# A change to a kernel

A Trainium2 kernel in raw Bass. Each change is traced through the code before it is run; then its result is given, and at the end why.

## The inputs

From the reference program:

~~~python
D_MODEL = 1024
BATCH = 1
SEQ = 256
DEPTH = 1
DA_HEADS = 4
DA_HEAD_DIM = 64
DA_WIDTH = DA_HEADS * 2 * DA_HEAD_DIM
SB_HEADS = 8
SB_HEAD_DIM = 64
SB_WIDTH = SB_HEADS * SB_HEAD_DIM
ROPE_THETA = 10000.0
Q_BLOCK = 128
IN_SIZES = (DA_WIDTH, DA_WIDTH, DA_WIDTH, SB_WIDTH, SB_WIDTH, SB_WIDTH, D_MODEL, D_MODEL)
IN_WIDTH = 3 * DA_WIDTH + 3 * SB_WIDTH + 2 * D_MODEL
N_EXPERTS = 32
TOP_K = 4
D_FF = D_MODEL
SWIGLU_LIMIT = 7.0
SWIGLU_ALPHA = 1.702
MOE_BLOCK = 256
NORM_EPS = 1e-5
kernel_name = "hybrid_diffattn_stickbreak_moe"
_drawn_inputs = setup_inputs
def setup_inputs(seed: int = 0) -> dict:
    key = jax.random.key(seed)
    ks = jax.random.split(key, 24)
    f32 = jnp.float32
    L, D, E, F = DEPTH, D_MODEL, N_EXPERTS, D_FF
    def nrm(k, shape, scale):
        return jax.random.normal(k, shape, f32) * scale
    return {
        "x": nrm(ks[0], (BATCH, SEQ, D), 1.0),
        "norm_mix_g": 1.0 + nrm(ks[1], (L, D), 0.01),
        "w_in": nrm(ks[2], (L, D, IN_WIDTH), D ** -0.5),
        "lambda_q1": nrm(ks[3], (L, DA_HEAD_DIM), 0.1),
        "lambda_k1": nrm(ks[4], (L, DA_HEAD_DIM), 0.1),
        "lambda_q2": nrm(ks[5], (L, DA_HEAD_DIM), 0.1),
        "lambda_k2": nrm(ks[6], (L, DA_HEAD_DIM), 0.1),
        "da_subln_g": 1.0 + nrm(ks[7], (L, 2 * DA_HEAD_DIM), 0.01),
        "w_da_out": nrm(ks[8], (L, DA_WIDTH, D), DA_WIDTH ** -0.5),
        "w_sb_out": nrm(ks[9], (L, SB_WIDTH, D), SB_WIDTH ** -0.5),
        "w_o": nrm(ks[10], (L, D, D), D ** -0.5),
        "norm_ffn_g": 1.0 + nrm(ks[11], (L, D), 0.01),
        "w_router": nrm(ks[12], (L, D, E), D ** -0.5),
        "b_router": nrm(ks[13], (L, E), 0.01),
        "w_gate": nrm(ks[14], (L, E, D, F), D ** -0.5),
        "b_gate": nrm(ks[15], (L, E, F), 0.01),
        "w_up": nrm(ks[16], (L, E, D, F), D ** -0.5),
        "b_up": nrm(ks[17], (L, E, F), 0.01),
        "w_down": nrm(ks[18], (L, E, F, D), F ** -0.5),
        "b_down": nrm(ks[19], (L, E, D), 0.01),
        "norm_final_g": 1.0 + nrm(ks[20], (D,), 0.01),
    }
def setup_inputs(seed=0):
    import zlib
    import numpy as np
    out = dict(_drawn_inputs(seed))
    spreads = {}
    factors = {'lambda_q2': 25.781,
     'da_subln_g': 3.667,
     'b_gate': 21.592,
     'b_up': 31.649,
     'b_down': 51.857,
     'norm_final_g': 200.0,
     'norm_ffn_g': 3.603,
     'b_router': 2.703}
    for name, (base, spread) in spreads.items():
        noise = np.random.default_rng([zlib.crc32(name.encode()), seed]).standard_normal(out[name].shape)
        drawn = base * np.exp(spread * noise) if base else spread * noise
        out[name] = __import__('jax').numpy.asarray(drawn.astype(out[name].dtype))
    for name, factor in factors.items():
        out[name] = (out[name] * factor).astype(out[name].dtype)
    return out
~~~

## The kernel

This version passes the check below. Parts that the changes do not touch are left out, as marked.

~~~python
from contextlib import ExitStack
import numpy as np
import concourse.bass as bass
import concourse.mybir as mybir
from concourse.alu_op_type import AluOpType as ALU
F32 = mybir.dt.float32
BF16 = mybir.dt.bfloat16
I32 = mybir.dt.int32
ACT = mybir.ActivationFunctionType
AX = mybir.AxisListType
P = 128
T = 256
NT = T // P
D = 1024
KC = D // P
# ... lines 16 to 18 left out
W512 = 512
E = 32
FF = 1024
TOP_K = 4
SLOTS = T // 4
ROUNDS = T // SLOTS
PAIRS = E // 2
PAIRS_PER_ITER = 2
ITERS = PAIRS // PAIRS_PER_ITER
SLOTS_AT_ALL = 12
SLOT_COLS = 4096
HEAD_LOADS = 14
LOADS_PER_PAIR = 12
# ... lines 32 to 36 left out
FIRST_COLS = T + W512
# ... lines 38 to 53 left out
def constants():
# ... lines 55 to 64 left out
    c[:, C_IOTA:C_IOTA + SLOTS] = 1.0 + np.arange(SLOTS)[None, :]
# ... lines 66 to 70 left out
    def __init__(self, engine, semaphore, base=0):
        self.engine, self.semaphore, self.base, self.n = engine, semaphore, base, 0
# ... lines 73 to 79 left out
HEAD_SLOT = {1: 1, 2: 2, 3: 3, 4: 4, 5: 5, 6: 6, 7: 7, 8: 1, 9: 2, 10: 3, 11: 5, 12: 4, 13: 6}
# ... lines 81 to 87 left out
STEP_COLS = {QA: 0, KA: 512, VA: 1024, QB: 1536, KB: 2048, VB: 2560, GA0: 3072, GA1: 3584, GB0: 4096, GB1: 4608}
DVE_STEPS_PER_ITER = 6
SC_PER_PAIR = 4
SC_AHEAD = SC_PER_PAIR - 1
SLOT_OF = [7, 1, 8, 0, 2, 9, 3, 5, 10, 4, 6, 11]
assert sorted(SLOT_OF) == list(range(SLOTS_AT_ALL))
# ... lines 94 to 99 stand in the diff
    with ctx:
        def sb(name, cols, dt=F32):
            return ctx.enter_context(nc.sbuf_tensor(name, [P, cols], dt))
        def sem(name):
            return ctx.enter_context(nc.semaphore(name))
        ring = sb("ring", SLOTS_AT_ALL * SLOT_COLS)
        def whole(s):
            at = SLOT_OF.index(s)
            return ring[:, at * SLOT_COLS:(at + 1) * SLOT_COLS]
        def unit(m):
            return ring[:, 2 * m * SLOT_COLS:2 * (m + 1) * SLOT_COLS]
        def slot(s, rows, cols):
            return whole(s).rearrange("p (c n) -> p c n", c=rows)
        x_t = sb("x", NT * D)
        xT_r = sb("xT", D)
        g_r = sb("g", D)
        r_va = sb("region_va", D)
        def carve(region, start, cols):
            return region[:, start:start + cols]
        r_kv = carve(whole(8), 0, 2048)
        cst2 = carve(whole(8), 2048, C_KEEP - C_SEED)
        lam_in = carve(whole(8), 2048 + C_KEEP - C_SEED, 256)
        rope_t = carve(whole(8), 2304 + C_KEEP - C_SEED, 2 * T)
        r_w = carve(whole(9), 0, 4 * (BLOCKS + SEG))
        r_wt = carve(whole(9), 4 * (BLOCKS + SEG), 768)
        r_qa = carve(whole(10), 0, 2048)
        r_ka = carve(whole(10), 2048, 1024)
        r_o = carve(whole(10), 3072, 1024)
        r_a1 = carve(whole(11), 0, 2048)
        r_a2 = carve(whole(11), 2048, 2048)
        r_ob = xT_r[:, :]
        r_tb = g_r[:, :]
        ident = sb("ident", P)[:, :]
        iota = sb("iota", SLOTS)[:, :]
# ... lines 134 to 136 left out
        g_ffn = sb("g_ffn", KC)
        g_sub = sb("g_sub", 1)
        br = sb("br", E)
        bias3 = sb("bias3", 2 * D, BF16)[:, :].rearrange("p (w n) -> p w n", w=2)
# ... lines 141 to 143 left out
        first = ring[:, SLOT_OF.index(10) * SLOT_COLS:SLOT_OF.index(10) * SLOT_COLS + KC + KC * FIRST_COLS]
# ... lines 145 to 164 left out
        g_s = o_s = g_r[:, :]
# ... lines 166 to 169 left out
        xT = xT_r[:, :].rearrange("p (c s) -> p c s", c=KC)
# ... lines 171 to 206 left out
        hTm = r_va[:, :].rearrange("p (c s) -> p c s", c=KC)
# ... lines 208 to 238 left out
        sel_r, gs_r, gT_r = sb("sel", NT * P), sb("gs", NT * P), sb("g_T", NT * P)
        s_sel = sel_r[:, :].rearrange("p (a s) -> p a s", a=NT)
        gs = gs_r[:, :].rearrange("p (a s) -> p a s", a=NT)
        g_T = gT_r[:, :]
        wr3 = gT_r[:, :].rearrange("p (c e) -> p c e", c=KC)
# ... lines 244 to 257 left out
        def bank(b, n=1):
            return ps[:, b * W512:(b + n) * W512]
        def seven_bank(k, g):
            return bank(seven_banks(k)[g])[:, 0:T].rearrange("p (f t) -> p f t", f=2)
        def pair_bank(q):
            return 2 * (q % 2)
        Y_B = 4
        slot_loaded = [sem(f"slot_loaded{s}") for s in range(SLOTS_AT_ALL)]
        unit_loaded = [sem(f"unit_loaded{m}") for m in range(UNITS)]
        third_even = sem("third_even")
# ... lines 268 to 277 stand in the diff
        ld_bd4, ld_gfin, ld_bias, ld_bias3 = sem("ld_bd4"), sem("ld_gfin"), sem("ld_bias"), sem("ld_bias3")
        stored = sem("stored")
        const_cast, zeroed = sem("const_cast"), sem("zeroed")
        dve_own, act_own = sem("dve_own"), sem("act_own")
        rstd_ready = sem("rstd_ready")
        squared, summed, sum_spread, rooted, hg_ready, h_ready = (sem(n) for n in (
# ... lines 284 to 301 left out
        rk_first, sel_first, gat_mid, xT_mid = sem("rk_first"), sem("sel_first"), sem("gat_mid"), sem("xT_mid")
# ... lines 303 to 306 left out
        sel_ready, oh_ready, gat_done, xT_ready, gat_first, xT_first = (sem(n) for n in (
            "sel_ready", "oh_ready", "gat_done", "xT_ready", "gat_first", "xT_first"))
        up_half = sem("up_half")
        g_clipped, gs_ready, gt_done, gt_ready, sig_ready, act_ready = (sem(n) for n in (
            "g_clipped", "gs_ready", "gt_done", "gt_ready", "sig_ready", "act_ready"))
        ht_done, hT_ready, down_done, o_ready, sc_done, y_added = (sem(n) for n in (
            "ht_done", "hT_ready", "down_done", "o_ready", "sc_done", "y_added"))
# ... lines 314 to 317 left out
        def rounds_after_first(engine, body, before=None, resume=None):
            engine.wait_ge(nr_ready, 1)
            rounds = engine.value_load(nr_i[0:1, 0:1], min_val=1, max_val=ROUNDS)
            with engine.If(rounds > 1):
                if resume:
                    resume()
                with engine.Fori(1, rounds) as r:
                    if before:
                        before(r)
                    with engine.Fori(0, ITERS) as i:
                        body(i, r * ITERS + i)
# ... lines 329 to 331 left out
        def _(sp_):
            def load_first():
                for c in range(KC):
                    lo = KC + c * FIRST_COLS if c else 0
                    hi = KC + (c + 1) * FIRST_COLS
                    sp_.dma_start(first[:, lo:hi], first_d[:, lo:hi]).then_inc(ld_first[c], 16)
            def small_loads():
                sp_.dma_start(cst2, const_d[:, C_SEED:C_KEEP]).then_inc(ld_const, 16)
                sp_.dma_start(rope_t, const_d[:, C_ROPE:C_ROPE + 2 * T]).then_inc(ld_const, 16)
                sp_.dma_start(iota, const_d[:, C_IOTA:C_IOTA + SLOTS]).then_inc(ld_const, 16)
# ... lines 342 to 348 left out
            def later_loads():
                sp_.dma_start(br[:, :], b_router[0].partition_broadcast(P)).then_inc(ld_router, 16)
                sp_.dma_start(wr3, w_router.rearrange("(c p) e -> p c e", c=KC)).then_inc(ld_router, 16)
# ... lines 352 to 357 left out
            for n in HEAD_ORDER:
# ... lines 359 to 361 left out
                    for a in range(NT):
                        sp_.dma_start(x3[:, a, :], x_d[a * P:(a + 1) * P, :]).then_inc(ld_x[a], 16)
                if n == 4:
                    sp_.wait_ge(step_done, QB + 1)
                if n == 8:
                    later_loads()
                if n in HEAD_BEFORE:
                    sp_.wait_ge(step_done, HEAD_BEFORE[n] + 1)
                sp_.dma_start(whole(HEAD_SLOT[n]), head_v[n - 1]).then_inc(slot_loaded[HEAD_SLOT[n]], 16)
            def load_half(row, p):
                m, odd = divmod(p, 2)
                cols = slice(odd * SLOT_COLS, (odd + 1) * SLOT_COLS)
                sp_.dma_start(whole(SLOT_OF[p]), experts_v[row][:, cols]
                              ).then_inc(unit_loaded[m] if odd else slot_loaded[SLOT_OF[p]], 16)
            def load_columns(row, p, lo, hi, loaded):
                at = (p % 2) * SLOT_COLS
                sp_.dma_start(whole(SLOT_OF[p])[:, lo:hi], experts_v[row][:, at + lo:at + hi]).then_inc(loaded, 16)
            def load_unit(row, m):
                sp_.dma_start(unit(m), experts_v[bass.ds(row, 1)].rearrange("k p n -> (k p) n")
                              ).then_inc(unit_loaded[m], 16)
            def load_last(row):
                p = LOADS_PER_PAIR - 1
                for c, loaded in enumerate((last_rows, unit_loaded[UNITS - 1])):
                    cols = slice(c * (SLOT_COLS // 2), (c + 1) * (SLOT_COLS // 2))
                    from_cols = slice((2 + c) * (SLOT_COLS // 2), (3 + c) * (SLOT_COLS // 2))
                    sp_.dma_start(whole(SLOT_OF[p])[:, cols], experts_v[row][:, from_cols]).then_inc(loaded, 16)
            def load_iteration(i, it, opening=False, closing=False):
                for q in range(PAIRS_PER_ITER):
                    if i is None and q == 0:
                        continue
# ... lines 392 to 398 stand in the diff
                        if n == PAIRS_PER_ITER and m == 0:
                            for p, loaded in enumerate((third_even, unit_loaded[0])):
                                sp_.wait_ge(load_used, n * LOADS_PER_PAIR + p + 1)
                                load_columns(row, p, 0, SLOT_COLS, loaded)
                            continue
                        for p in (2 * m, 2 * m + 1):
                            if i is None and p < HALVED:
                                sp_.wait_ge(first_rows_used, p + 2 if p else 1)
# ... lines 407 to 423 stand in the diff
            slot_free = {7: (step_done, GA1 + 1), 1: (step_done, GB0 + 1), 8: (da_read, HEADS), 0: (step_done, GB1 + 1),
                         2: (step_done, GB1 + 1), 9: (tro, 1), 3: (yb_done, 7), 5: (ya_done, 7),
                         10: (mix_ready, 4), 6: (wo_done, 5), 11: (wo_done, 8)}
            lower, upper = SLOT_OF.index(HEAD_SLOT[12]), SLOT_OF.index(HEAD_SLOT[13])
            for p in range(lower):
                sp_.wait_ge(*slot_free[SLOT_OF[p]])
                load_half(p // 2, p)
            sp_.wait_ge(mix_ready, 4)
            load_columns(UNITS - 1, LOADS_PER_PAIR - 1, SLOT_COLS // 2, SLOT_COLS, early_rows)
            sp_.wait_ge(*slot_free[HEAD_SLOT[13]])
            load_half(upper // 2, upper)
            sp_.wait_ge(wo_done, 6)
            load_columns(lower // 2, lower, 0, SLOT_COLS // 2, early_lower)
            sp_.wait_ge(wo_done, 8)
            load_columns(lower // 2, lower, SLOT_COLS // 2, SLOT_COLS,
                         unit_loaded[lower // 2] if lower % 2 else slot_loaded[HEAD_SLOT[12]])
            sp_.wait_ge(*slot_free[SLOT_OF[LOADS_PER_PAIR - 1]])
            load_columns(UNITS - 1, LOADS_PER_PAIR - 1, 0, SLOT_COLS // 2, unit_loaded[UNITS - 1])
            sp_.wait_ge(rt_done, 2)
            sp_.dma_start(bd4, b_down4).then_inc(ld_bd4, 16)
            load_iteration(None, 0)
            load_iteration(1, 1, opening=True)
            with sp_.Fori(2, ITERS - 1) as i:
                load_iteration(i, i)
            load_iteration(ITERS - 1, ITERS - 1, closing=True)
            rounds = rounds_after_first(sp_, load_iteration)
            sp_.wait_ge(ht_done, rounds * (2 * PAIRS))
            sp_.dma_start(gfin, norm_final_g.partition_broadcast(P)).then_inc(ld_gfin, 16)
            for a in range(NT):
                for half in range(2):
                    cols = slice(half * W512, (half + 1) * W512)
# ... lines 455 to 458 left out
        def _(pool):
# ... lines 460 to 478 left out
            for half in range(2):
                cols = slice(half * W512, (half + 1) * W512)
# ... lines 481 to 483 left out
        def _(act):
            own = Steps(act, act_own)
            act.dma_start(ident, const_d[:, C_ID:C_ID + P]).then_inc(ld_id, 16)
# ... lines 487 to 496 left out
            nc.scalar.activation(roots, bank(0)[:, 0:T], ACT.Sqrt, scale=1.0 / D, bias=eps).then_inc(rooted, 1)
# ... lines 498 to 625 left out
            nc.scalar.activation(std[:, 1:2], ssq[:, 1:2], ACT.Sqrt, scale=1.0 / D, bias=root_bias).then_inc(std2_ready, 1)
# ... lines 627 to 631 left out
            def expert_iteration(i, it):
                for q in range(PAIRS_PER_ITER):
                    n = it * PAIRS_PER_ITER + q
                    first, second = pair_bank(q), pair_bank(q + 1)
                    act.wait_ge(g_clipped, n + 1)
                    nc.scalar.activation(sg_s, g_s, ACT.Sigmoid, scale=ALPHA).then_inc(sig_ready, 1)
                    act.wait_ge(gt_done, n + 1)
                    nc.scalar.copy(g_T, bank(first)[:, 0:T]).then_inc(gt_ready, 1)
                    for b in range(2):
                        act.wait_ge(ht_done, n * 2 + b + 1)
                        nc.scalar.copy(hTm[:, 4 * b:4 * b + 4, :],
                                       bank(second + b).rearrange("p (c s) -> p c s", c=4)).then_inc(hT_ready, 1)
                    for b in range(2):
                        if b == 0:
                            act.wait_ge(down_done, n + 1)
                        else:
                            act.wait_ge(load_used, it * LOADS_PER_ITER + LOADS_PER_PAIR * (q + 2))
                        nc.scalar.copy(o_s[:, b * W512:(b + 1) * W512], bank(first + b)).then_inc(o_ready, 1)
# ... lines 650 to 670 left out
        def _(dve):
# ... lines 672 to 688 left out
            dve.wait_ge(hg_ready, KC)
# ... lines 690 to 722 left out
            def block_sums(k):
                i = SEVEN[k]
                (b11, b12), (b21, b22) = blocks_of(i)
                dve.wait_ge(slot_loaded[HEAD_SLOT[i]], 16 * head_turn(i))
# ... lines 727 to 866 left out
            dve.wait_ge(slot_loaded[HEAD_SLOT[10]], 16 * 2)
# ... lines 868 to 919 left out
            dve.wait_ge(slot_loaded[HEAD_SLOT[11]], 16 * 2)
            nc.vector.tensor_tensor(d12, d12, d11, ALU.subtract).then_inc(half_sums, 1)
            for half in range(2):
                dve.wait_ge(slot_loaded[HEAD_SLOT[12 + half]], 16 * 2)
# ... lines 924 to 948 left out
            def gate_stick(tokens, features):
                own.settle()
                to = corner(sgb, tokens, features)
                return nc.vector.tensor_tensor(to, corner(mixT, tokens, features), to, ALU.mult)
            def mix(tokens, features):
                to = corner(mixT, tokens, features)
# ... lines 955 to 957 left out
                nc.vector.tensor_tensor(to, to, corner(sgb, tokens, features), ALU.add).then_inc(mix_ready, 1)
# ... lines 959 to 1057 left out
            def one_hot(q, pair):
# ... lines 1059 to 1061 left out
                last.then_inc(oh_ready, 1)
# ... lines 1063 to 1135 left out
            last.then_inc(sel_ready, 1)
            rank(1, bank(4)[:, E:2 * E])
            def select(pair):
                for a in range(NT):
                    last = select_tokens(pair, a)
                last.then_inc(sel_ready, 1)
            def gathered(n_value, banks):
                for b in range(2):
                    dve.wait_ge(gat_done, n_value * 2 - 1 + b)
                    nc.vector.tensor_tensor(xT[:, 4 * b:4 * b + 4, :],
                                            bank(banks + b).rearrange("p (c s) -> p c s", c=4),
                                            g_ffn[:, 4 * b:4 * b + 4].unsqueeze(2).to_broadcast([P, 4, P]),
                                            ALU.mult).then_inc(xT_ready, 1)
# ... lines 1149 to 1184 left out
            def expert_iteration(i, it, closing=False):
                steps = Steps(dve, dve_own, it * DVE_STEPS_PER_ITER + base)
                for q in range(PAIRS_PER_ITER):
                    n = it * PAIRS_PER_ITER + q
                    pair = i * PAIRS_PER_ITER + q
                    first, second = pair_bank(q), pair_bank(q + 1)
                    dve.wait_ge(load_used, it * LOADS_PER_ITER + LOADS_PER_PAIR * (q + 1) + 4)
                    nc.vector.tensor_scalar(g_s, bank(first, 2), LIMIT, None, ALU.min).then_inc(g_clipped, 1)
                    for k in range(2):
                        for a in range(NT):
                            last = nc.vector.tensor_scalar(gs[:, a, k * SLOTS:(k + 1) * SLOTS], iota,
                                                           rkx[:, a, bass.ds(pair * 2 + k, 1)],
                                                           gx[:, a, bass.ds(pair * 2 + k, 1)], ALU.is_equal, ALU.mult)
                    last.then_inc(gs_ready, 1)
                    select(pair + 1)
                    one_hot((q + 1) % 2, pair + 1)
                    dve.wait_ge(sig_ready, n + 1)
                    steps.step(nc.vector.tensor_tensor(g_s, g_s, sg_s, ALU.mult))
                    steps.settle()
                    for half in range(2):
                        cols = slice(half * W512, (half + 1) * W512)
                        if half == 0:
                            dve.wait_ge(up_half, n + 1)
                        else:
                            dve.wait_ge(load_used, it * LOADS_PER_ITER + LOADS_PER_PAIR * (q + 1) + 8)
                        steps.step(nc.vector.tensor_scalar(u_s[:, cols], bank(second + half), LIMIT, -LIMIT, ALU.min,
                                                           ALU.max))
                        steps.settle()
                        nc.vector.scalar_tensor_tensor(out=g_s[:, cols], in0=u_s[:, cols], scalar=1.0, in1=g_s[:, cols],
                                                       op0=ALU.add, op1=ALU.mult).then_inc(act_ready, 1)
                    if not (closing and q == PAIRS_PER_ITER - 1):
                        gathered(n + 2, first)
                assert steps.n == DVE_STEPS_PER_ITER
            dve.wait_ge(sc_done, SC_AHEAD)
# ... lines 1219 to 1221 left out
            def next_round(r):
                nc.vector.tensor_scalar(rkx, rkx, -float(SLOTS), None, ALU.add).then_inc(rank_moved, 1)
# ... lines 1224 to 1227 left out
            def add_experts(a):
                for half in range(2):
                    cols = slice(half * W512, (half + 1) * W512)
                    dve.wait_ge(sc_done, rounds * (SC_PER_PAIR * PAIRS) + 2 * a + half)
# ... lines 1232 to 1253 left out
        def _(pe):
            mm = nc.tensor.matmul
            def wait_slot(n):
                pe.wait_ge(slot_loaded[HEAD_SLOT[n]], 16 * head_turn(n))
# ... lines 1258 to 1308 left out
            def spread_sum():
                pe.wait_ge(zeroed, 1)
                pe.wait_ge(summed, 1)
                mm(bank(0)[:, 0:T], ones, sums[0], start=True, stop=True).then_inc(sum_spread, 1)
# ... lines 1313 to 1321 left out
            def stick_scores(g):
                for hh in (0, 2):
# ... lines 1324 to 1326 left out
                    for c, rows, z in pair:
                        mm(z[:, T:BLOCKS], qbT[rows, c, P:T], kbT[rows, c, P:T], start=True, stop=True).then_inc(sb_z, 1)
# ... lines 1329 to 1395 left out
            def head_values(hd):
# ... lines 1397 to 1402 left out
                mm(o[:, P:T], w[:, T:BLOCKS], v[:, 1], start=True, stop=True).then_inc(da_o, 1)
# ... lines 1404 to 1516 left out
            def first_ranks(c):
                if c == 0:
                    pe.wait_ge(mask_ready, 1)
                    mm(bank(5)[:, 0:E], su_b[:, :], mask_b[:, 0, :], start=True, stop=True).then_inc(rk_first, 1)
# ... lines 1521 to 1529 left out
            def gather_first_tokens(part):
                b, chunks = GATHER_PARTS[part]
                for k, c in enumerate(chunks):
                    mm(bank(b)[:, k * P:(k + 1) * P], x3[:, 0, c * P:(c + 1) * P], s_sel[:, 0, :],
                       start=k == 0, stop=False, skip_group_check=True)
            def gather_second_tokens(part, done):
                b, chunks = GATHER_PARTS[part]
                for k, c in enumerate(chunks):
                    last = mm(bank(b)[:, k * P:(k + 1) * P], x3[:, 1, c * P:(c + 1) * P],
                              s_sel[:, 1, :], start=False, stop=True, skip_group_check=True)
                last.then_inc(done, 1)
            def first_bias(half):
                mm(bank(pair_bank(0) + half), oh[0][0:3 * E, :], bias3[0:3 * E, 0, half * W512:(half + 1) * W512],
                   start=True, stop=False, skip_group_check=True)
# ... lines 1544 to 1547 left out
            pe.wait_ge(oh_ready, 1)
            first_bias(1)
            pe.wait_ge(sel_first, 1)
            for part in range(3):
                gather_first_tokens(part)
            r = bank(4)
            pe.wait_ge(mask_ready, 2)
            mm(r[:, E:2 * E], one_b[:, :], mask_b[:, 0, :], start=True, stop=False).then_inc(load_used, LOADS_PER_PAIR)
            mm(r[:, E:2 * E], su_b[:, :], mask_b[:, 1, :], start=False, stop=True)
            mm(r[:, 2 * E:3 * E], one_b[:, :], mask_b[:, 0, :], start=True, stop=False)
            mm(r[:, 2 * E:3 * E], one_b[:, :], mask_b[:, 1, :], start=False, stop=True).then_inc(rk_done, 1)
            def gather(banks, chunks):
                for c in chunks:
                    for a in range(NT):
                        last = mm(bank(banks + c // 4)[:, (c % 4) * P:(c % 4 + 1) * P], x3[:, a, c * P:(c + 1) * P],
                                  s_sel[:, a, :], start=a == 0, stop=a == NT - 1)
                    if c % 4 == 3:
                        last.then_inc(gat_done, 1)
                return last
            def biases(n, which, banks):
                for half in range(2):
                    mm(bank(banks + half), oh[n % 2][0:3 * E, :], bias3[0:3 * E, which, half * W512:(half + 1) * W512],
                       start=True, stop=False, skip_group_check=True)
            first_bias(0)
            gather_first_tokens(3)
            pe.wait_ge(sel_ready, 1)
            for part in range(2):
                gather_second_tokens(part, gat_first)
            gather_second_tokens(2, gat_done)
            def spread_gates():
                pe.wait_ge(g4_ready, 1)
                nc.tensor.transpose(bank(5)[:, 0:P], gs_r[:, 0:P], ident).then_inc(g4_done, 1)
            def start_y():
                pe.wait_ge(gates_T_ready, 1)
                pe.wait_ge(ld_bd4, 16)
                for r in range(4):
# ... lines 1584 to 1718 stand in the diff
            rounds_after_first(pe, expert_iteration, resume=gather_again)
def rotary_columns():
    return np.arange(W512).reshape(2, 4, 2, HD // 2).transpose(0, 2, 1, 3).reshape(W512)
_PLAIN = ["lambda_q1", "lambda_k1", "lambda_q2", "lambda_k2", "da_subln_g"]
def by_partition(w, cols):
    return np.ascontiguousarray(w[:, cols].reshape(-1, P, cols.stop - cols.start).transpose(1, 0, 2)).reshape(P, -1)
def head_weights(a):
    out = np.empty((HEAD_LOADS, P, SLOT_COLS), np.float32)
    for n, step in enumerate(STEP_OF_SLOT):
        c0 = STEP_COLS[step]
        if step in (QA, KA):
            out[n] = by_partition(a["w_in"][:, c0 + rotary_columns()], slice(0, W512))
        elif step != QB:
            out[n] = by_partition(a["w_in"], slice(c0, c0 + W512))
    out[10] = by_partition(a["w_sb_out"], slice(0, D))
    out[11] = by_partition(a["w_da_out"], slice(0, D))
    for half in range(2):
        out[12 + half] = by_partition(a["w_o"], slice(half * W512, (half + 1) * W512))
    return out[1:].reshape((HEAD_LOADS - 1) * P, SLOT_COLS)
def first_operands(a):
    x_cols = by_partition(a["x"].reshape(T, D)[::-1].T, slice(0, T)).reshape(P, KC, T)
    w_cols = by_partition(a["w_in"], slice(STEP_COLS[QB], STEP_COLS[QB] + W512)).reshape(P, KC, W512)
    gains = a["norm_mix_g"].reshape(KC, P).T
    return np.concatenate([gains, np.concatenate([x_cols, w_cols], 2).reshape(P, KC * FIRST_COLS)], 1)
def expert_weights(a):
    out = np.empty((PAIRS, 3, 2, P, 4, 2, D), np.float32)
    for w, name in enumerate(("w_gate", "w_up", "w_down")):
        out[:, w] = a[name].reshape(PAIRS, 2, 2, 4, P, D).transpose(0, 2, 4, 3, 1, 5)
    return out.reshape(PAIRS * UNITS * P, 2 * SLOT_COLS)
def kernel(**inputs):
# ... lines 1749 to 1758 left out
    give("x", a["x"].reshape(T, D)[::-1])
# ... lines 1760 to 1777 left out
~~~

## The check

Each version is built for the chip and then run in the instruction-level simulator with its race detector on. The run must end, and the outputs must be finite and agree with the reference within bounds. A version can fail by a data race, a semaphore race, a deadlock, NaN or inf, wrong values, a read of memory that it has not written, or a refusal by the build. The simulator fills memory that was never written with NaN and refuses most reads of bytes that still belong to an earlier tile.

## Change 1, to the kernel above

~~~diff
--- before.py
+++ after.py
@@ -94,6 +94,9 @@
 UNITS = LOADS_PER_PAIR // 2
 START_FILL = 8
 HALVED = 5
+SECOND_PAIR_LOADS = [5, 4, 3, 2, 2, 2]
+def unit_count(n, m):
+    return (n + SECOND_PAIR_LOADS[m]) * 16
 def build(nc, x_d, first_d, lam_q1, lam_k1, lam_q2, lam_k2, subln_g, norm_ffn_g, w_router, b_router, b_gate, b_up,
           b_down4, norm_final_g, head_d, experts_d, const_d, out_d):
     ctx = ExitStack()
@@ -268,10 +271,9 @@
         ld_first, last_rows = [sem(f"ld_first{c}") for c in range(KC)], sem("last_rows")
         load_used = sem("load_used")
         early_rows, first_rows_used = sem("early_rows"), sem("first_rows_used")
-        early_lower, early_columns = sem("early_lower"), sem("early_columns")
+        early_lower = sem("early_lower")
         w_sums, m_sums, out_read = sem("w_sums"), sem("m_sums"), sem("out_read")
         half_sums, out_copied, blocks_used = sem("half_sums"), sem("out_copied"), sem("blocks_used")
-        early_half = [sem(f"early_half{p}") for p in range(HALVED)]
         ld_x = [sem(f"ld_x{a}") for a in range(NT)]
         ld_id, ld_const, ld_const2 = sem("ld_id"), sem("ld_const"), sem("ld_const2")
         ld_vectors, ld_router = sem("ld_vectors"), sem("ld_router")
@@ -392,7 +394,7 @@
                     n = it * PAIRS_PER_ITER + q
                     for m in range(UNITS):
                         row = ((0 if i is None else i) * PAIRS_PER_ITER + q) * UNITS + m
-                        if not (closing or i is None or (opening and n == PAIRS_PER_ITER and m == 0)):
+                        if not (closing and q or i is None or (opening and n == PAIRS_PER_ITER and m == 0)):
                             sp_.wait_ge(load_used, n * LOADS_PER_PAIR + 2 * m + 2)
                             load_unit(row, m)
                             continue
@@ -407,17 +409,18 @@
                                 if p == 0:
                                     to, from_ = (r[:, 0:2 * D].rearrange("p (k n) -> p k n", k=2)
                                                  for r in (whole(SLOT_OF[p]), experts_v[row]))
-                                    sp_.dma_start(to[:, :, 0:W512], from_[:, :, 0:W512]).then_inc(early_columns, 16)
+                                    sp_.dma_start(to[:, :, 0:W512], from_[:, :, 0:W512]).then_inc(unit_loaded[m], 16)
                                     sp_.wait_ge(first_rows_used, 2)
-                                    sp_.dma_start(to[:, :, W512:D], from_[:, :, W512:D]).then_inc(early_half[p], 16)
+                                    sp_.dma_start(to[:, :, W512:D], from_[:, :, W512:D]).then_inc(unit_loaded[m], 16)
                                 else:
-                                    load_columns(row, p, 0, SLOT_COLS // 2, early_half[p])
+                                    load_columns(row, p, 0, SLOT_COLS // 2, unit_loaded[m])
                                 sp_.wait_ge(load_used, n * LOADS_PER_PAIR + p + 1)
-                                load_columns(row, p, SLOT_COLS // 2, SLOT_COLS,
-                                             unit_loaded[m] if p % 2 else slot_loaded[SLOT_OF[p]])
+                                load_columns(row, p, SLOT_COLS // 2, SLOT_COLS, unit_loaded[m])
                                 continue
                             sp_.wait_ge(load_used, n * LOADS_PER_PAIR + p + 1)
-                            if n == PAIRS - 1 and p == LOADS_PER_PAIR - 1:
+                            if i is None:
+                                load_columns(row, p, 0, SLOT_COLS, unit_loaded[m])
+                            elif p == LOADS_PER_PAIR - 1:
                                 load_last(row)
                             else:
                                 load_half(row, p)
@@ -1584,135 +1587,135 @@
                     rows = slice(r * E, (r + 1) * E)
                     last = mm(bank(Y_B + r), gates_T[rows, :], bd4[rows, :], start=True, stop=True)
                 last.then_inc(sc_done, SC_AHEAD)
-            def expert_iteration(i, it, opening=False, closing=False):
-                for q in range(PAIRS_PER_ITER):
-                    n = it * PAIRS_PER_ITER + q
-                    first_pair, last_pair = opening and q == 0, closing and q == PAIRS_PER_ITER - 1
-                    first, second = pair_bank(q), pair_bank(q + 1)
-                    def loaded(m):
-                        s = SLOT_OF[m]
-                        if opening and q == 1 and m < HALVED:
-                            pe.wait_ge(early_half[m], 16)
-                            if m == 0:
-                                pe.wait_ge(early_columns, 16)
-                        if first_pair and m == LOADS_PER_PAIR - 1:
-                            pe.wait_ge(early_rows, 16)
-                        if first_pair and s == HEAD_SLOT[12]:
-                            pe.wait_ge(early_lower, 16)
-                        if m % 2 == 0 and (opening or closing):
-                            before = list(HEAD_SLOT.values()).count(s)
-                            pe.wait_ge(slot_loaded[s], (before + (1 if opening else 3) + q) * 16)
+            def expert_pair(n, q, first_pair=False, last_pair=False):
+                first, second = pair_bank(q), pair_bank(q + 1)
+                def loaded(m):
+                    s = SLOT_OF[m]
+                    if first_pair and m == LOADS_PER_PAIR - 1:
+                        pe.wait_ge(early_rows, 16)
+                    if first_pair and s == HEAD_SLOT[12]:
+                        pe.wait_ge(early_lower, 16)
+                    if first_pair or last_pair:
+                        before = list(HEAD_SLOT.values()).count(s)
+                        if m % 2 == 0:
+                            pe.wait_ge(slot_loaded[s], (before + (1 if first_pair else 2)) * 16)
                         elif last_pair and m == LOADS_PER_PAIR - 1:
                             pe.wait_ge(last_rows, 16)
                         else:
-                            if m == 0:
-                                pe.wait_ge(third_even, 16)
-                            pe.wait_ge(unit_loaded[m // 2], (n + 1) * 16)
-                        return whole(s).rearrange("p (c k n) -> p c k n", k=2, c=2)
-                    def gate_or_up(which, banks):
-                        if which == 1 or not first_pair:
-                            biases(q, which, banks)
-                        for m in range(4):
-                            w = loaded(4 * which + m)
-                            if which == 0 and m == 3 and first_pair:
-                                spread_gates()
-                            if which == 0 and first_pair:
-                                pe.wait_ge(*((xT_first, 1), (xT_ready, 1), (xT_mid, 1), (xT_ready, 2))[m])
-                            elif which == 0 and m % 2 == 0:
-                                pe.wait_ge(xT_ready, n * 2 + 1 + m // 2)
-                            by_half = which == 1 and m == 3
-                            for c, half in (((0, 0), (1, 0), (0, 1), (1, 1)) if by_half else
-                                            ((0, 0), (0, 1), (1, 0), (1, 1))):
-                                if first_pair and which == 0 and (c, half) == (1, 0):
-                                    if m == 0:
-                                        pe.wait_ge(xT_first, 2)
-                                    if m == 1:
-                                        gather_second_tokens(3, gat_mid)
-                                    if m == 2:
-                                        gather_first_tokens(4)
-                                        gather_second_tokens(4, gat_done)
-                                for k in range(2):
-                                    rows = slice(k * SLOTS, (k + 1) * SLOTS)
-                                    last = mm(bank(banks + half)[rows, :], xT[:, 2 * m + c, rows],
-                                              w[:, c, k, half * W512:(half + 1) * W512], start=False,
-                                              stop=m == 3 and c == 1, skip_group_check=True)
-                                if by_half and (c, half) == (1, 0):
-                                    last.then_inc(up_half, 1)
-                                if first_pair and (4 * which + m < HALVED and (c, half) == (0, 1) or
-                                                   4 * which + m == 0 and (c, half) == (0, 0)):
-                                    last.then_inc(first_rows_used, 1)
-                            last.then_inc(load_used, 1)
-                            if which == 1 and m == 1:
-                                transpose_gates()
-                    def transpose_gates():
-                        pe.wait_ge(gs_ready, n + 1)
-                        for a in range(NT):
-                            last = nc.tensor.transpose(bank(first)[:, a * P:(a + 1) * P], gs[:, a, :], ident)
-                        last.then_inc(gt_done, 1)
-                    pe.wait_ge(oh_ready, n + 1)
-                    def gather_next():
-                        pe.wait_ge(sel_ready, n + 2)
-                        gather(first, range(KC))
-                    gate_or_up(0, first)
-                    if first_pair:
-                        start_y()
-                    gate_or_up(1, second)
-                    pe.wait_ge(gt_ready, n + 1)
-                    if q == 1 and not last_pair:
-                        gather_next()
-                    def transpose_hidden(b):
-                        pe.wait_ge(act_ready, n * 2 + b + 1)
-                        for c in range(4 * b, 4 * b + 4):
-                            last = nc.tensor.transpose(bank(second + b)[:, (c % 4) * P:(c % 4 + 1) * P],
-                                                       g_s[:, c * P:(c + 1) * P], ident)
-                        last.then_inc(ht_done, 1)
-                    transpose_hidden(0)
-                    if q == 1 and not last_pair:
-                        pe.wait_ge(xT_ready, n * 2 + 4)
-                    def down(w, m, half, c):
-                        for k in range(2):
-                            rows = slice(k * SLOTS, (k + 1) * SLOTS)
-                            last = mm(bank(first + half)[rows, :], hTm[:, 2 * m + c, rows],
-                                      w[:, c, k, half * W512:(half + 1) * W512], start=m == 0 and c == 0,
-                                      stop=m == 3 and c == 1, skip_group_check=True)
-                        return last
-                    def scatter(a, half):
-                        if a == 0:
-                            pe.wait_ge(o_ready, n * 2 + half + 1)
-                        mm(bank(Y_B + 2 * a + half), g_T[:, a * P:(a + 1) * P], o_s[:, half * W512:(half + 1) * W512],
-                           start=False, stop=True, skip_group_check=True).then_inc(sc_done, 1)
-                    for m in range(3):
-                        w = loaded(8 + m)
-                        pe.wait_ge(hT_ready, n * 2 + m // 2 + 1)
-                        for c in range(2):
-                            for half in range(2):
-                                last = down(w, m, half, c)
+                            pe.wait_ge(unit_loaded[m // 2], 16 if first_pair else unit_count(n, m // 2))
+                    elif m % 2 == 0:
+                        if m == 0 and q == 0:
+                            pe.wait_ge(third_even, 16)
+                        pe.wait_ge(unit_loaded[m // 2], unit_count(n, m // 2))
+                    return whole(s).rearrange("p (c k n) -> p c k n", k=2, c=2)
+                def gate_or_up(which, banks):
+                    if which == 1 or not first_pair:
+                        biases(q, which, banks)
+                    for m in range(4):
+                        w = loaded(4 * which + m)
+                        if which == 0 and m == 3 and first_pair:
+                            spread_gates()
+                        if which == 0 and first_pair:
+                            pe.wait_ge(*((xT_first, 1), (xT_ready, 1), (xT_mid, 1), (xT_ready, 2))[m])
+                        elif which == 0 and m % 2 == 0:
+                            pe.wait_ge(xT_ready, n * 2 + 1 + m // 2)
+                        by_half = which == 1 and m == 3
+                        for c, half in (((0, 0), (1, 0), (0, 1), (1, 1)) if by_half else
+                                        ((0, 0), (0, 1), (1, 0), (1, 1))):
+                            if first_pair and which == 0 and (c, half) == (1, 0):
+                                if m == 0:
+                                    pe.wait_ge(xT_first, 2)
+                                if m == 1:
+                                    gather_second_tokens(3, gat_mid)
+                                if m == 2:
+                                    gather_first_tokens(4)
+                                    gather_second_tokens(4, gat_done)
+                            for k in range(2):
+                                rows = slice(k * SLOTS, (k + 1) * SLOTS)
+                                last = mm(bank(banks + half)[rows, :], xT[:, 2 * m + c, rows],
+                                          w[:, c, k, half * W512:(half + 1) * W512], start=False,
+                                          stop=m == 3 and c == 1, skip_group_check=True)
+                            if by_half and (c, half) == (1, 0):
+                                last.then_inc(up_half, 1)
+                            if first_pair and (4 * which + m < HALVED and (c, half) == (0, 1) or
+                                               4 * which + m == 0 and (c, half) == (0, 0)):
+                                last.then_inc(first_rows_used, 1)
                         last.then_inc(load_used, 1)
-                        if m == 0:
-                            transpose_hidden(1)
-                    w = loaded(11)
-                    if last_pair:
-                        down(w, 3, 0, 0)
-                        down(w, 3, 1, 0)
-                        pe.wait_ge(unit_loaded[UNITS - 1], (n + 1) * 16)
-                        down(w, 3, 0, 1).then_inc(down_done, 1)
-                        down(w, 3, 1, 1).then_inc(load_used, 1)
-                    else:
-                        for c in range(2):
-                            last = down(w, 3, 0, c)
-                        last.then_inc(down_done, 1)
-                        for c in range(2):
-                            last = down(w, 3, 1, c)
-                        last.then_inc(load_used, 1)
+                        if which == 1 and m == 1:
+                            transpose_gates()
+                def transpose_gates():
+                    pe.wait_ge(gs_ready, n + 1)
                     for a in range(NT):
+                        last = nc.tensor.transpose(bank(first)[:, a * P:(a + 1) * P], gs[:, a, :], ident)
+                    last.then_inc(gt_done, 1)
+                pe.wait_ge(oh_ready, n + 1)
+                def gather_next():
+                    pe.wait_ge(sel_ready, n + 2)
+                    gather(first, range(KC))
+                gate_or_up(0, first)
+                if first_pair:
+                    start_y()
+                gate_or_up(1, second)
+                pe.wait_ge(gt_ready, n + 1)
+                if q == 1 and not last_pair:
+                    gather_next()
+                def transpose_hidden(b):
+                    pe.wait_ge(act_ready, n * 2 + b + 1)
+                    for c in range(4 * b, 4 * b + 4):
+                        last = nc.tensor.transpose(bank(second + b)[:, (c % 4) * P:(c % 4 + 1) * P],
+                                                   g_s[:, c * P:(c + 1) * P], ident)
+                    last.then_inc(ht_done, 1)
+                transpose_hidden(0)
+                if q == 1 and not last_pair:
+                    pe.wait_ge(xT_ready, n * 2 + 4)
+                def down(w, m, half, c):
+                    for k in range(2):
+                        rows = slice(k * SLOTS, (k + 1) * SLOTS)
+                        last = mm(bank(first + half)[rows, :], hTm[:, 2 * m + c, rows],
+                                  w[:, c, k, half * W512:(half + 1) * W512], start=m == 0 and c == 0,
+                                  stop=m == 3 and c == 1, skip_group_check=True)
+                    return last
+                def scatter(a, half):
+                    if a == 0:
+                        pe.wait_ge(o_ready, n * 2 + half + 1)
+                    mm(bank(Y_B + 2 * a + half), g_T[:, a * P:(a + 1) * P], o_s[:, half * W512:(half + 1) * W512],
+                       start=False, stop=True, skip_group_check=True).then_inc(sc_done, 1)
+                for m in range(3):
+                    w = loaded(8 + m)
+                    pe.wait_ge(hT_ready, n * 2 + m // 2 + 1)
+                    for c in range(2):
                         for half in range(2):
-                            scatter(a, half)
-                    if q == 0:
-                        gather_next()
-            expert_iteration(0, 0, opening=True)
-            with pe.Fori(1, ITERS - 1) as i:
-                expert_iteration(i, i)
-            expert_iteration(ITERS - 1, ITERS - 1, closing=True)
+                            last = down(w, m, half, c)
+                    last.then_inc(load_used, 1)
+                    if m == 0:
+                        transpose_hidden(1)
+                w = loaded(11)
+                if last_pair:
+                    down(w, 3, 0, 0)
+                    down(w, 3, 1, 0)
+                    pe.wait_ge(unit_loaded[UNITS - 1], unit_count(n, UNITS - 1))
+                    down(w, 3, 0, 1).then_inc(down_done, 1)
+                    down(w, 3, 1, 1).then_inc(load_used, 1)
+                else:
+                    for c in range(2):
+                        last = down(w, 3, 0, c)
+                    last.then_inc(down_done, 1)
+                    for c in range(2):
+                        last = down(w, 3, 1, c)
+                    last.then_inc(load_used, 1)
+                for a in range(NT):
+                    for half in range(2):
+                        scatter(a, half)
+                if q == 0:
+                    gather_next()
+            def expert_iteration(i, it):
+                for q in range(PAIRS_PER_ITER):
+                    expert_pair(it * PAIRS_PER_ITER + q, q)
+            expert_pair(0, 0, first_pair=True)
+            with pe.Fori(0, ITERS - 1) as i:
+                expert_pair(i * PAIRS_PER_ITER + 1, 1)
+                expert_pair(i * PAIRS_PER_ITER + 2, 0)
+            expert_pair(PAIRS - 1, 1, last_pair=True)
             def gather_again():
                 pe.wait_ge(sel_ready, PAIRS + 1)
                 gather(pair_bank(1), range(KC))
~~~

### Trace

1. Inventory, hunk by hunk.
- Hunk 1 adds SECOND_PAIR_LOADS = [5, 4, 3, 2, 2, 2] and unit_count(n, m) = (n + S[m]) * 16.
- Hunk 2 removes semaphores early_columns and early_half[0..4].
- Hunk 3 changes the load_unit condition, so pair 14 (closing, q = 0) now loads whole units.
- Hunk 4: pair 1's loads (i is None) all increment unit_loaded[m] instead of early_columns, early_half[p] and slot_loaded. load_last is chosen by p == 11.
- Hunk 5: PE's expert_iteration becomes expert_pair. Pair 0 and pair 15 are peeled, and pairs 1..14 run in Fori(0, 7) as (2i+1, q=1), (2i+2, q=0). Waits in loaded() change. Banks, matmuls and the other semaphores keep their form.

2. Pair 0 counts. `lower` = SLOT_OF.index(4) = 9 and `upper` = SLOT_OF.index(6) = 10. load_half(p//2, p) for p = 0..8 sends even p to slot_loaded and odd p to unit_loaded[m]. The final part of p=9 goes to unit_loaded[4], and the final part of p=11 to unit_loaded[5]. Each unit_loaded[m] therefore receives exactly 16 from pair 0. PE's pair 0 waits for 16 at odd m and for slot_loaded (before + 1) * 16 at even m. As totals these are right.

3. Pair 1 counts. p=0 is three DMAs (two column parts plus the second half) and p=1 is two: unit 0 gets 5. p=2 and p=3 are two each: unit 1 gets 4. p=4 is two and p=5 is one: unit 2 gets 3. Units 3, 4 and 5 get 2 each. That equals SECOND_PAIR_LOADS. With pair 0's one, unit 0 stands at 6*16 = 96 = unit_count(1, 0), and unit 5 at 3*16 = 48 = unit_count(1, 5). No deadlock comes from the table.

4. Middle and last trips. Pair 2, m=0: p=0 goes to third_even and p=1 to unit_loaded[0], giving 7*16 = 112 = unit_count(2, 0); PE waits third_even only for q == 0, which covers n=2. Pair 7 has 1 + 5 + 6 = 12 = 7 + 5. Pair 14 is now a load_unit: 14 + S. Pair 15: even p add to slot_loaded, making (before + 2) * 16, which matches the literal 2; odd p add one each to reach 15 + S. p=11 is split into last_rows and unit_loaded[5], and PE waits for both around down(). Later rounds start at n=16 with 16 + S. All agree.

5. Is a slot overwritten too early? load_used starts at 12 through the `then_inc(load_used, LOADS_PER_PAIR)`. Pair 14's load_unit waits 14*12 + 2m + 2, meaning both halves of unit m of pair 13 are used. Pair 1's halved loads wait first_rows_used p+2 (p=0: 1 for its first columns, then 2), or load_used 12+p+1, as before the change. The data accesses to the ring stay ordered against the earlier readers.

6. PE order after peeling: 0, then (1,2), ..., (13,14), then 15. q parity matches n parity, so pair_bank and oh[n % 2] stay aligned: biases(q, ...) takes 1 for n=1. gather_next keeps its place for both parities and is skipped only in pair 15. That regrouping leaves engine order intact.

7. Can any wait now be met by more than one set of increments? Take unit_loaded[0] in pair 0. The needed DMA is pair 0's p=1 (slot 1), and PE waits for it only at m=1: `pe.wait_ge(unit_loaded[m // 2], 16 if first_pair else ...)`. Before that, at m=0, PE waits only slot_loaded[7] among the weight semaphores, then runs (c, half) = (0,0) and does `last.then_inc(first_rows_used, 1)`.

8. On SP, pair 1's p=0 waits `first_rows_used, p + 2 if p else 1`, so 1, then issues the `[:, :, 0:W512]` DMA with `.then_inc(unit_loaded[m], 16)`, m=0. A second one follows at first_rows_used 2, which PE raises after (0,1) of the same m=0. Both may be issued before PE reaches its m=1 wait for 16.

9. Does something prove that pair 0's p=1 DMA has completed by then? SP issued it earlier on the same queue and, in the printed code, never waits on it. PE's m=0 consumes slot 7, not slot 1. The Trainium skill's "DMA: Bandwidth & Descriptors" says completion is not FIFO per issuing engine, and that two in-flight DMAs sharing a semaphore can fill each other's count, so a wait passes before the first has fully landed. Here 16 on unit_loaded[0] can be assembled from pair 0's p=1 and pair 1's p=0 increments, or wholly from the latter. PE could then read slot 1 before its weights landed. Nothing closes this.

10. Was it so before? Those two DMAs went to early_columns and early_half[0], and the p=0 remainder to slot_loaded[7]. The first pair 1 increment on unit_loaded[0] was p=1's second half, behind load_used 14, past PE's m=1 wait. The removed semaphores were the separation. third_even separates the pair 2 p=0 load from pair 1 in the same manner.

11. Unit 1 repeats it. Pair 1 p=2 is issued at first_rows_used 4 (during PE's m=2) into unit_loaded[1], while PE's 16-wait comes at m=3. p=4 is issued into unit 2 before m=5. p=6 waits load_used 19, reached after m=6, before PE's unit_loaded[3] wait at m=7; p=8 and p=10 likewise for units 4 and 5. The waits at m=1 and m=3 have the fault; those at m=5 and later come after PE's wait for `ld_bd4`, which SP loads after all of pair 0's loads.

12. Do pair 1's own waits suffer? PE asks for the complete total 96 at m=0, and pair 2's p=0 uses third_even. Pair 2's p=1 needs load_used 26, after that wait. Units m>=1 reload only once both halves are used. In pair 15, odd p loads start after pair 14 has waited for the whole unit. These are sound.

13. Weighing: counts balance, so a hang is unlikely, and the values may well come out right when p=1 lands early. Yet the ordering fault at unit_loaded[0] >= 16 in pair 0 exists regardless of timing, and a detector of unordered increments should meet it first. The same missing order would permit a data race on slot 1, but the semaphore wait is its source. The forecast is a semaphore race.

Verdict before the run: it fails with a semaphore race (chance of passing: 9 in 100).

### Result

The version failed with a semaphore race.

~~~text
SemaphoreRace: SP (I-140) increments semaphore 112:unit_loaded0 from 16 to 32 and is not ordered after PE (I-3032)'s wait for it >= 16, which can be met by SP (I-112) (incremented it to 16) and also by this update: on hardware the wait may pass after either.
~~~

## Trying a fix

Steps 7 to 9 found this fault. PE's I-3032 is pair 0's m=1 wait for `unit_loaded0` >= 16; SP's I-112 is pair 0's p=1 load, and I-140 pair 1's first p=0 load. The cure to try: pair 0's odd loads go to semaphores that pair 1's loads do not raise; step 11 gives the other unit.

~~~diff
--- before.py
+++ after.py
@@ -97,5 +97,5 @@
 SECOND_PAIR_LOADS = [5, 4, 3, 2, 2, 2]
 def unit_count(n, m):
-    return (n + SECOND_PAIR_LOADS[m]) * 16
+    return (n + (SECOND_PAIR_LOADS[m] - 1)) * 16
 def build(nc, x_d, first_d, lam_q1, lam_k1, lam_q2, lam_k2, subln_g, norm_ffn_g, w_router, b_router, b_gate, b_up,
           b_down4, norm_final_g, head_d, experts_d, const_d, out_d):
@@ -431,5 +431,5 @@
             for p in range(lower):
                 sp_.wait_ge(*slot_free[SLOT_OF[p]])
-                load_half(p // 2, p)
+                load_columns(p // 2, p, 0, SLOT_COLS, slot_loaded[SLOT_OF[p]])
             sp_.wait_ge(mix_ready, 4)
             load_columns(UNITS - 1, LOADS_PER_PAIR - 1, SLOT_COLS // 2, SLOT_COLS, early_rows)
@@ -440,7 +440,7 @@
             sp_.wait_ge(wo_done, 8)
             load_columns(lower // 2, lower, SLOT_COLS // 2, SLOT_COLS,
-                         unit_loaded[lower // 2] if lower % 2 else slot_loaded[HEAD_SLOT[12]])
+                         slot_loaded[HEAD_SLOT[12]])
             sp_.wait_ge(*slot_free[SLOT_OF[LOADS_PER_PAIR - 1]])
-            load_columns(UNITS - 1, LOADS_PER_PAIR - 1, 0, SLOT_COLS // 2, unit_loaded[UNITS - 1])
+            load_columns(UNITS - 1, LOADS_PER_PAIR - 1, 0, SLOT_COLS // 2, slot_loaded[SLOT_OF[LOADS_PER_PAIR - 1]])
             sp_.wait_ge(rt_done, 2)
             sp_.dma_start(bd4, b_down4).then_inc(ld_bd4, 16)
@@ -1598,10 +1598,10 @@
                     if first_pair or last_pair:
                         before = list(HEAD_SLOT.values()).count(s)
-                        if m % 2 == 0:
+                        if first_pair or m % 2 == 0:
                             pe.wait_ge(slot_loaded[s], (before + (1 if first_pair else 2)) * 16)
                         elif last_pair and m == LOADS_PER_PAIR - 1:
                             pe.wait_ge(last_rows, 16)
                         else:
-                            pe.wait_ge(unit_loaded[m // 2], 16 if first_pair else unit_count(n, m // 2))
+                            pe.wait_ge(unit_loaded[m // 2], unit_count(n, m // 2))
                     elif m % 2 == 0:
                         if m == 0 and q == 0:
~~~

Pair 0 now waits only on slot_loaded for its slots, which pair 1 never increments. unit_loaded starts with pair 1, so unit 0 reaches 80 there and each later count falls by 16. Odd slots 1, 5 and 4 now add a third increment to semaphores with head waits; it should follow those waits, since the load already had to follow the reads after them. A reader in a left-out line is the remaining risk. Chance of passing: 88 in 100.

The patched version passed the check.

The run confirms the cure: pair 0's odd waits no longer share a count with pair 1's loads. It gives up no printed overlap. The forecast's "waits only on slot_loaded for its slots" is false: PE also waits `early_rows` at m=11 and `early_lower` at p=9. No hunk was tested alone, left-out readers of `slot_loaded` stay unseen, and the patched version was not run on a chip.

## Why change 1 failed

The message names the increment that is not ordered after the wait. The deciding rule is in the Trainium skill's "DMA: Bandwidth & Descriptors": DMAs need not complete in issue order, and two in flight on one semaphore can fill each other's count. On a chip, PE could pass the wait and multiply stale weights (not run). Before the change, `early_columns` and `early_half` took pair 1's early parts, and `slot_loaded` the rest of its even loads.

The trace in hindsight. The forecast was right. Step 9 decided it, resting on steps 7 and 8. Recounted: loads 5, 4, 3, 2, 2, 2; 96 and 112 for unit 0; `load_used` 19 for p=6; `first_rows_used` 6 for p=4; two exposed waits, at m = 1 and 3. The failing run settles unit 0 only. Step 11's wait at m=3 is unreported, but follows from the same code, and the patched version has neither, because all six odd waits moved to `slot_loaded`. There unit 0 stands at 80 and 96 where the trace counted 96 and 112.

To carry over. When DMA loads are merged onto one cumulative semaphore, balanced totals are not enough: for each wait, check that every load on that semaphore which the wait does not count is ordered after the wait, or after the completion of the loads that it does count, particularly where a peeled first trip waits for a partial total.
